# A change to a kernel

A Trainium2 kernel in Tile for eight cores. Each change is traced through the code before it is run; then its result is given, and at the end why.

## The inputs

From the reference program:

~~~python
D_MODEL = 1024
BATCH = 1
SEQ = 512
DEPTH = 2
CHUNK = 64
N_META = 16
SSM_GROUP = 16
SSM_GROUPS = D_MODEL // SSM_GROUP
SSM_STATE = 64
SSM_DT_MIN = 1e-3
SSM_DT_MAX = 1e-1
N_HEADS = 16
N_KV_HEADS = 4
HEAD_DIM = 64
Q_PER_KV = N_HEADS // N_KV_HEADS
WINDOW = 128
WINDOW_CHUNKS = WINDOW // CHUNK
QKV_DIM = (N_HEADS + 2 * N_KV_HEADS) * HEAD_DIM
D_FF = -(-8 * D_MODEL // (3 * 256)) * 256
RMS_EPS = 1e-5
NEG_INF = -1e30
kernel_name = "interleaved_s5_swa_sink_hybrid"
_drawn_inputs = setup_float32
def setup_float32(seed: int = 0) -> dict:
    key = jax.random.key(0)
    ks = jax.random.split(key, 24)
    n_ssm = (DEPTH + 1) // 2
    n_att = DEPTH // 2
    f32 = jnp.float32
    nrm = lambda k, shape, s: jax.random.normal(k, shape, f32) * s
    n_idx = jnp.arange(SSM_STATE, dtype=f32)
    return {
        "x": nrm(ks[0], (BATCH, SEQ, D_MODEL), 1.0),
        "meta_tokens": nrm(ks[1], (N_META, D_MODEL), 1.0),
        "ln_mix": 1.0 + nrm(ks[2], (DEPTH, D_MODEL), 0.02),
        "ln_ffn": 1.0 + nrm(ks[3], (DEPTH, D_MODEL), 0.02),
        "ssm_lam_re": -0.5 + nrm(ks[4], (n_ssm, SSM_GROUPS, SSM_STATE), 0.01),
        "ssm_lam_im": math.pi * n_idx[None, None, :] + nrm(ks[5], (n_ssm, SSM_GROUPS, SSM_STATE), 0.01),
        "ssm_log_dt": jax.random.uniform(ks[6], (n_ssm, SSM_GROUPS), f32,
                                         minval=math.log(SSM_DT_MIN), maxval=math.log(SSM_DT_MAX)),
        "ssm_b_re": nrm(ks[7], (n_ssm, SSM_GROUPS, SSM_STATE, SSM_GROUP), (2 * SSM_GROUP) ** -0.5),
        "ssm_b_im": nrm(ks[8], (n_ssm, SSM_GROUPS, SSM_STATE, SSM_GROUP), (2 * SSM_GROUP) ** -0.5),
        "ssm_c_re": nrm(ks[9], (n_ssm, SSM_GROUPS, SSM_GROUP, SSM_STATE), SSM_STATE ** -0.5),
        "ssm_c_im": nrm(ks[10], (n_ssm, SSM_GROUPS, SSM_GROUP, SSM_STATE), SSM_STATE ** -0.5),
        "ssm_d": nrm(ks[11], (n_ssm, D_MODEL), 1.0),
        "ssm_w_glu_a": nrm(ks[12], (n_ssm, D_MODEL, D_MODEL), D_MODEL ** -0.5),
        "ssm_w_glu_b": nrm(ks[13], (n_ssm, D_MODEL, D_MODEL), D_MODEL ** -0.5),
        "attn_w_qkv": nrm(ks[14], (n_att, D_MODEL, QKV_DIM), D_MODEL ** -0.5),
        "attn_b_qkv": nrm(ks[15], (n_att, QKV_DIM), 0.02),
        "attn_sinks": nrm(ks[16], (n_att, N_HEADS), 0.5),
        "attn_w_o": nrm(ks[17], (n_att, N_HEADS * HEAD_DIM, D_MODEL), (N_HEADS * HEAD_DIM) ** -0.5),
        "attn_b_o": nrm(ks[18], (n_att, D_MODEL), 0.02),
        "ffn_w_gate": nrm(ks[19], (DEPTH, D_MODEL, D_FF), D_MODEL ** -0.5),
        "ffn_w_up": nrm(ks[20], (DEPTH, D_MODEL, D_FF), D_MODEL ** -0.5),
        "ffn_w_down": nrm(ks[21], (DEPTH, D_FF, D_MODEL), D_FF ** -0.5),
        "ln_f": 1.0 + nrm(ks[22], (D_MODEL,), 0.02),
    }
def setup_float32(seed=0):
    import zlib
    import numpy as np
    out = dict(_drawn_inputs(seed))
    spreads = {}
    factors = {'ln_mix': 5.061,
     'ln_ffn': 2.93,
     'ssm_lam_re': 64.0,
     'attn_b_qkv': 2.863,
     'attn_sinks': 64.0,
     'attn_b_o': 19.821,
     'ln_f': 7.964}
    for name, (base, spread) in spreads.items():
        noise = np.random.default_rng([zlib.crc32(name.encode()), seed]).standard_normal(out[name].shape)
        drawn = base * np.exp(spread * noise) if base else spread * noise
        out[name] = __import__('jax').numpy.asarray(drawn.astype(out[name].dtype))
    for name, factor in factors.items():
        out[name] = (out[name] * factor).astype(out[name].dtype)
    return out
def setup_inputs():
    return {k: jnp.asarray(v).astype(jnp.bfloat16) for k, v in setup_float32(0).items()}
~~~

## The kernel

This version passes the check below. Parts that the changes do not touch are left out, as marked.

~~~python
import math
import concourse.bass as bass
from concourse import mybir
ALL = ("core_a", "core_b", "hbm")
G8 = [list(range(8))]
BF = mybir.dt.bfloat16
F32 = mybir.dt.float32
HF = mybir.dt.float16
AF = mybir.ActivationFunctionType
OP = mybir.AluOpType
AX = mybir.AxisListType
D = 1024
T = 8
NCH = 66
TOK = ((0, 144), (144, 128), (272, 128), (400, 128))
DF = 352
EPS = 1e-5
MAGIC = 12582912.0
class Bank:
    def __init__(self, shape, dt, name):
        self.shape, self.dt, self.name, self.t = shape, dt, name, None
    def __call__(self):
        return self.t
class Eng:
    last, all = None, []
    def __init__(self, e):
        self.e = e
    def __getattr__(self, name):
        f = getattr(self.e, name)
        def call(*a, **k):
            Eng.last = f(*a, **k)
            Eng.all.append(Eng.last)
            return Eng.last
        return call
class Op:
    pass
class Sched:
    LAT = 0.13
    ENGS = ("IN", "PE", "ACT", "DVE", "POOL", "SP")
    def __init__(self, psp):
        self.psp, self.ops, self.writer, self.readers, self.m = psp, [], {}, {}, 0
    def __call__(self, eng, cost, outs, ins, fn, dma=0.0):
# ... lines 43 to 134 left out
    def emit(self):
# ... lines 136 to 151 left out
        for op in order:
            for b in op.banks:
                if b.t is None:
                    b.t = self.psp.tile(b.shape, b.dt, name=b.name, tag=f"bank{bank[b]}")
# ... lines 156 to 175 left out
    def replay(self):
# ... lines 177 to 184 left out
        for op in Sched.last:
            for b in op.banks:
                if b.t is None:
                    b.t = self.psp.tile(b.shape, b.dt, name=b.name, tag=f"bank{banks[ids[b]]}")
# ... lines 189 to 205 left out
PLAN = None
# ... lines 207 to 229 left out
PARTS = ((0, 34), (34, 32))
def bc(ap, axis, n):
    ap = ap.unsqueeze(axis)
    shape = list(ap.shape)
    shape[axis] = n
    return ap.to_broadcast(shape)
def kernel(tc, ins, outs):
    nc = tc.nc
    from contextlib import ExitStack
    with ExitStack() as st:
        sb = st.enter_context(tc.sbuf_pool(name="sb", bufs=1))
        ps = st.enter_context(tc.psum_pool(name="ps", bufs=1))
        build(tc, nc, ins, outs[0], sb, ps)
def build(tc, nc, ins, out, sb, psp):
    pe, ve, ac, po, sy = (Eng(e) for e in (nc.tensor, nc.vector, nc.scalar, nc.gpsimd, nc.sync))
    def S(shape, dt, name):
        return sb.tile(shape, dt, name=name)
    def X(shape, dt, name, tag):
        return sb.tile(shape, dt, name=name, tag=tag)
    def tt(eng, o, a, b, op):
        return eng.tensor_tensor(out=o, in0=a, in1=b, op=op)
    def ts(eng, o, a, s1, s2, op0, op1=OP.bypass):
        return eng.tensor_scalar(out=o, in0=a, scalar1=s1, scalar2=s2, op0=op0, op1=op1)
    def stt(o, a, s, b, op0, op1):
        return ve.scalar_tensor_tensor(out=o, in0=a, scalar=s, in1=b, op0=op0, op1=op1)
    def act(o, i, f, **k):
        return ac.activation(out=o, in_=i, func=f, **k)
    def mm(o, l, r, start, stop):
        return pe.matmul(o, l, r, start=start, stop=stop)
    xs = S([NCH, T, 128], BF, "xs")
    lam = S([8, 2, 2, 64], BF, "lam")
    ldt = S([128, 8], BF, "ldt")
    braw = S([128, 8, 16], BF, "braw")
    craw = S([128, 4, 64], BF, "craw")
    rows = S([128, 2, 128], BF, "rows")
    cols = S([128, 8], BF, "cols")
    AGP = "R p f -> S p R f"
    sy.dma_start(out=lam[:, 0], in_=bc(ins["ssm_lam_re"][0], 1, 2))
    sy.dma_start(out=lam[:, 1], in_=bc(ins["ssm_lam_im"][0], 1, 2))
    sy.dma_start(out=xs[2:NCH], in_=ins["x"][0].rearrange("(c t) d -> c t d", t=T))
    ac.dma_start(out=ldt[:], in_=ins["ssm_log_dt"][0].partition_broadcast(128))
    ac.preload_act_table_set("natural_log_exp_and_others")
    ac.dma_start(out=xs[0:2], in_=ins["meta_tokens"].rearrange("(c t) d -> c t d", t=T))
    for i, nm in enumerate(("ssm_b_re", "ssm_b_im")):
        sy.dma_start(out=braw[64 * i:64 * i + 64], in_=ins[nm][0].rearrange("g n p -> n g p"))
    sy.dma_start(out=rows[:, 0], in_=ins["ln_mix"][0].partition_broadcast(128))
    c_src = [ins[nm][0].rearrange("g p n -> (g p) n") for nm in ("ssm_c_re", "ssm_c_im")]
    sy.dma_start(out=craw[:, 0:4:3], in_=bc(c_src[0], 1, 2))
    sy.dma_start(out=craw[:, 1:3], in_=bc(c_src[1], 1, 2))
    sy.dma_start(out=rows[:, 1], in_=ins["ssm_d"][0].partition_broadcast(128))
    wglu = S([128, 2, 8, 128], BF, "wglu")
    wgu = [S([128, 2, 8, 384], BF, f"wgu{l}") for l in range(2)]
    wdn = [S([128, 3, D], BF, f"wdn{l}") for l in range(2)]
    wq = S([128, 8, 128], BF, "wq")
    wkv = S([128, 8, 2, 64], BF, "wkv")
    wo = S([128, 8, 128], BF, "wo")
    lnf = S([32, D], BF, "lnf")
    col = lambda ap: ap.unsqueeze(1)
    pid = sy.partition_id()
    kvo = (pid // 2) * 64
    wide = S([128, 240], BF, "wide")
    po.memset(wide[:], 1.0)
    po.affine_select(out=wide[:], in_=wide[:], pattern=[[-1, 240]], compare_op=OP.is_equal,
                     fill=0.0, base=0, channel_multiplier=1)
    ident = wide[:, 0:128]
    kt = S([128, 17], F32, "kt")
    po.iota(kt[:, 0:9], pattern=[[-1, 9]], base=8, channel_multiplier=0, allow_small_or_imprecise_dtypes=True)
    po.iota(kt[:, 9:17], pattern=[[1, 8]], base=1, channel_multiplier=0, allow_small_or_imprecise_dtypes=True)
    for l in range(2):
        ve.memset(wgu[l][:, :, :, DF:384], 0.0)
        ve.memset(wdn[l][96:128, 2], 0.0)
    halfpi = S([128, 1], F32, "halfpi")
    ve.memset(halfpi[:], math.pi / 2)
    mhalf = S([128, 2], F32, "mhalf")
    ve.memset(mhalf[:], -0.5)
    ones16 = S([128, 128], HF, "ones16")
    ve.memset(ones16[:], 1.0)
    magic = S([128, 1], F32, "magic")
    ve.memset(magic[:], MAGIC)
    epst = S([128, 1], F32, "epst")
    ve.memset(epst[:], EPS)
    nsgn = S([128, 1], F32, "nsgn")
    ve.memset(nsgn[0:64], 1.0)
    ve.memset(nsgn[64:128], -1.0)
    onec = S([128, 128], BF, "onec")
    ve.memset(onec[:], 1.0 / D)
    one8 = S([128, 128], BF, "one8")
    ve.memset(one8[:], 0.0)
    ve.memset(one8[0:8], 1.0)
    blk = S([128, 8], BF, "blk")
    po.memset(blk[:], 1.0 / D)
    po.affine_select(out=blk[:], in_=blk[:], pattern=[[-16, 8]], compare_op=OP.is_ge,
                     fill=0.0, base=0, channel_multiplier=1)
    po.affine_select(out=blk[:], in_=blk[:], pattern=[[16, 8]], compare_op=OP.is_ge,
                     fill=0.0, base=15, channel_multiplier=-1)
    selt8 = S([64, 8], F32, "selt8")
    selt = S([64, 8, 16], F32, "selt")
    ve.tensor_reduce(out=selt8[:], in_=ident[0:64, 0:64].rearrange("k (r t) -> k t r", r=8), axis=AX.X, op=OP.add)
    ve.tensor_copy(selt[:], bc(selt8[:], 2, 16))
    JT = S([128, 128], BF, "JT")
    po.memset(JT[:], 0.0)
    ve.tensor_copy(JT[64:128, 0:64], ident[64:128, 64:128])
    ve.tensor_copy(JT[0:64, 64:128], ident[0:64, 0:64])
    ve.tensor_scalar(out=JT[64:128, 0:64], in0=JT[64:128, 0:64], scalar1=-1.0, scalar2=None, op0=OP.mult, op1=OP.bypass)
    Jm = S([128, 128], HF, "Jm")
    ve.memset(Jm[:], 0.0)
    ve.tensor_scalar(out=Jm[0:64, 64:128], in0=ident[0:64, 0:64], scalar1=-1.0, scalar2=None, op0=OP.mult, op1=OP.bypass)
    ve.tensor_copy(Jm[64:128, 0:64], ident[64:128, 64:128])
    id16 = S([128, 128], HF, "id16")
    ve.tensor_copy(id16[:], ident)
    kr = S([128, NCH], F32, "kr")
    po.iota(kr[:], pattern=[[8, NCH]], base=-8, channel_multiplier=0, allow_small_or_imprecise_dtypes=True)
    skm = S([128, 16], F32, "skm")
    ve.tensor_copy(skm[:], ident[:, 112:128])
    colf = S([128, 8], F32, "colf")
    def hold(dma, ins):
        tc.add_manual_dep(dma.ins, ins.ins.name, mybir.DependencyInfo(mybir.DependencyClass.Sync, mybir.DependencyReason.DATA),
                          reason="paces the loads between the exchanges")
# ... lines 348 to 350 left out
    def Bk(shape, dt, name):
        cnt[0] += 1
        return Bank(shape, dt, f"{name}_{cnt[0]}")
    cPE = lambda n: 0.00052 * n + 0.005
    cA = lambda n: 0.09 + 0.00085 * n
    cD = lambda n: 0.07 + 0.00105 * n
    cD2 = lambda n: 0.07 + 0.00053 * n
    cP = lambda n: 0.1 + 0.0018 * n
    cX = lambda n: 0.0057 * n + 0.05
    def mms(out, pairs, ncol, outs, ins):
        def go():
            ps_, o_ = pairs(), out()
            for i, (l, r) in enumerate(ps_):
                last = mm(o_, l, r, i == 0, i == len(ps_) - 1)
            return last
        o("PE", ncol, outs, ins, go)
    def table(name, keys=("tab",)):
        o("ACT", 1.28, keys, [], lambda: ac.preload_act_table_set(name))
    for k_, t_ in (("lam", 3.0), ("ldt", 2.8), ("xs", 4.2), ("sp", 4.4), ("tab", 2.0), ("braw", 5.0), ("rows", 6.5), ("craw", 6.0)):
        o("IN", t_, [k_], [], lambda: None)
    after = []
    def load(key, dma, dst, src, cost=0.5):
        o("SP", cost, [key], list(after), lambda: sy.dma_start(out=dst, in_=src), dma=dma)
    def load_rows(key, dst, src, dma, step=4):
        for k0 in range(0, 8, step):
            load((key, k0), dma * step / 8, dst[:, k0:k0 + step, 0:src.shape[2]], src[:, k0:k0 + step])
    kp = lambda ap: ap.rearrange("(k p) f -> p k f", p=128)
    keys8 = lambda key: [(key, 0), (key, 4)]
    wqkv = kp(ins["attn_w_qkv"][0])
    bqkv = ins["attn_b_qkv"][0].unsqueeze(1)
    def load_cols():
        for i, nm, l in ((0, "ln_ffn", 0), (1, "ln_mix", 1), (2, "ln_ffn", 1)):
            load(("cols", i), 0.06, cols[:, i:i + 1], col(ins[nm][l]))
        load(("cols", 3), 0.06, cols[:, 3:4], bqkv[bass.ds(pid * 128, 128)])
        for j in range(2):
            h = slice(64 * j, 64 * j + 64)
            load(("cols", 4, j), 0.06, cols[h, 4:5], bqkv[bass.ds(kvo + 1024 + 256 * j, 64)])
            load(("cols", 7, j), 0.06, cols[h, 7:8], ins["attn_sinks"][0:1, j:j + 1].to_broadcast([64, 1]))
        load(("cols", 6), 0.06, cols[:, 6:7], col(ins["attn_b_o"][0]))
    colkeys = [("cols", i) for i in (0, 1, 2, 3, 6)] + [("cols", i, j) for i in (4, 7) for j in range(2)]
    def load_gu(l):
        for i, nm in enumerate(("ffn_w_gate", "ffn_w_up")):
            load_rows(("wgu", l, i), wgu[l][:, i], kp(ins[nm][l]), 2.17)
    def load_dn(l):
        for i in range(2):
            load(("wdn", l, i), 0.8, wdn[l][:, i], ins["ffn_w_down"][l, 128 * i:128 * i + 128])
        load(("wdn", l, 2), 0.6, wdn[l][0:96, 2], ins["ffn_w_down"][l, 256:352])
    def loads0():
        after[:] = ["sp"]
        load_rows(("wglu", 1), wglu[:, 1], kp(ins["ssm_w_glu_b"][0]), 1.46)
        load_cols()
    def loads1():
        after[:] = ["ss0g"]
        load_rows(("wglu", 0), wglu[:, 0], kp(ins["ssm_w_glu_a"][0]), 1.46)
        load_gu(0)
        load_dn(0)
    def loads2():
        after[:] = [("GG", NC - 1)]
        load_rows("wq", wq[:], wqkv[:, :, bass.ds(pid * 128, 128)], 1.46)
        for j in range(2):
            load_rows(("wkv", j), wkv[:, :, j], wqkv[:, :, bass.ds(kvo + 1024 + 256 * j, 64)], 0.73)
        load_rows("wo", wo[:], kp(ins["attn_w_o"][0]), 1.46)
        load_gu(1)
        load_dn(1)
        load("lnf", 0.2, lnf[:], ins["ln_f"][:].partition_broadcast(32))
    NM = len(TOK)
    NT = [n for _, n in TOK]
    M0 = [16 if t == 0 else 0 for t, _ in TOK]
    NR = [n - z for n, z in zip(NT, M0)]
    CH = PARTS
    NC = len(CH)
    part_of = [max(i for i, (c, _) in enumerate(CH) if 8 * c <= t) for t, _ in TOK]
    TRIG = "silu_and_others"
    LNEXP = "natural_log_exp_and_others"
    GELU = "gelu_apprx_tanh_and_others"
    EXPTANH = "exp_and_others"
    plam = Bk([128, 2, 8], BF, "plam")
    lre = S([128, 8], F32, "lre")
    lim = S([128, 8], F32, "lim")
    dtt = S([128, 8], F32, "dtt")
    f1 = S([128, 8], F32, "f1")
    a1 = S([128, 8], F32, "a1")
    am = S([128, 8, 17], F32, "am")
    mag = S([128, 8, 17], F32, "mag")
    ph = S([128, 8, 17], F32, "ph")
    rr = S([128, 8, 17], F32, "rr")
    sn0 = S([128, 8, 17], F32, "sn0")
    cs0 = S([128, 8, 17], F32, "cs0")
    def ltr():
        for i in range(2):
            pe.transpose(plam()[:, i], lam[:, i], wide[0:8, 0:8])
    o("PE", 0.15, [plam], ["lam"], ltr)
    o("ACT", 0.1, ["dtt"], ["ldt", "tab"], lambda: act(dtt[:], ldt[:], AF.Exp))
    o("DVE", 0.08, ["lre"], [plam], lambda: ts(ve, lre[:], plam()[:, 0], -1e-4, None, OP.min))
    o("DVE", 0.08, ["lim"], [plam], lambda: ve.tensor_copy(lim[:], plam()[:, 1]))
    o("DVE", 0.08, ["a1"], ["lre", "dtt"], lambda: tt(ve, a1[:], lre[:], dtt[:], OP.mult))
    o("DVE", 0.08, ["f1"], ["lim", "dtt"], lambda: stt(f1[:], lim[:], 1.0 / (2 * math.pi), dtt[:], OP.mult, OP.mult))
    o("DVE", 0.2, ["am"], ["a1"], lambda: tt(ve, am[:], bc(a1[:], 2, 17), bc(kt[:], 1, 8), OP.mult))
    o("ACT", 0.2, ["mag"], ["am", "tab"], lambda: act(mag[:], am[:], AF.Exp))
    o("DVE", 0.2, ["ph"], ["f1"], lambda: tt(ve, ph[:], bc(f1[:], 2, 17), bc(kt[:], 1, 8), OP.mult))
    o("DVE", 0.21, ["rr"], ["ph"], lambda: stt(rr[:], ph[:], MAGIC, magic[:, 0:1].to_broadcast([128, 8 * 17]).rearrange("p (a b) -> p a b", a=8), OP.add, OP.subtract))
    o("DVE", 0.2, ["ph"], ["ph", "rr"], lambda: tt(ve, ph[:], ph[:], rr[:], OP.subtract))
    table(TRIG)
    o("ACT", 0.2, ["sn0"], ["ph", "tab"], lambda: act(sn0[:], ph[:], AF.Sin, scale=6.283185))
    o("DVE", 0.22, ["rr"], ["ph"], lambda: stt(rr[:], ph[:], -1.0, ph[:], OP.mult, OP.max))
    o("ACT", 0.2, ["cs0"], ["rr", "tab"], lambda: act(cs0[:], rr[:], AF.Sin, scale=-6.283185, bias=halfpi[:]))
    xT = Bk([128, 8, NCH], BF, "xT")
    xg = X([NCH, 8, T, 16], BF, "xg", "gt0")
    xv = xs[:].rearrange("c t (g p) -> c g t p", g=8)
    for h in range(2):
        o("ACT", 0.5, [("xg", h)], ["xs"], lambda h=h: ac.copy(xg[:, 4 * h:4 * h + 4], xv[:, 4 * h:4 * h + 4]))
    def xtr(h):
        for g in range(4 * h, 4 * h + 4):
            pe.transpose(xT()[:, g], xg[:, g].rearrange("c t p -> c (t p)"), wide[0:NCH, 0:NCH])
    for h in range(2):
        o("PE", 0.16, [(xT, h)], [("xg", h)], lambda h=h: xtr(h))
    sq = S([128, 8, NCH], BF, "sq")
    o("ACT", cA(528), ["sq"], [(xT, 0), (xT, 1)], lambda: act(sq[:], xT()[:], AF.Square))
    pss = Bk([8, NCH], F32, "pss")
    mms(lambda: pss()[:], lambda: [(blk[:], sq[:, g]) for g in range(8)], 0.35, [pss], ["sq"])
    ss0 = S([8, NCH], F32, "ss0")
    o("ACT", 0.15, ["ss0"], [pss], lambda: ac.copy(ss0[:], pss()[:]))
    ss0g = S([64, NCH], F32, "ss0g")
    shared, room = [], []
    def send(dst, src, **how):
        i = len(shared)
        shared.append(dst)
        def go():
            cc = room[0]
            inc = cc.remote_dma_broadcast_einops(dst, src, remote_sem=cc.sems[i], **how)
            cc.wait_inc(cc.sems[i], inc, acquire=[dst])
        return go
    ssx = send(ss0g[:], ss0[:], repeat="R p f -> S (R p) f")
# ... lines 484 to 494 left out
    LL = S([128, 2, 8, 17], F32, "LL")
# ... lines 496 to 500 left out
    def ffun():
        qr, qi = (bc(bc(q_[:], 2, 8), 1, 2) for q_ in (qre, qim))
        tt(ve, dif[:], LL[:, :, :, 0:8], LL[:, :, :, 1:9], OP.subtract)
        tt(ve, P1[:], dif[:], qr, OP.mult)
        tt(ve, P2[:], dif[:], qi, OP.mult)
        tt(ve, Fre[:], P1[:, 0], P2[:, 1], OP.add)
        tt(ve, Fim[:], P1[:, 1], P2[:, 0], OP.subtract)
    o("DVE", 1.1, ["F"], ["qre", "qim", "Lre", "Lim"], ffun)
    gain = rows[:, 0].rearrange("p (g c) -> p g c", g=8)
    BA = S([128, 8, 16], F32, "BA")
    BB = S([128, 8, 16], F32, "BB")
# ... lines 512 to 516 left out
    CA = S([128, 8, 16], F32, "CA")
    CB = S([128, 8, 16], F32, "CB")
    C16 = S([128, 8, 16], HF, "C16")
    def ctr():
        for i in range(2):
            pe.transpose(pc()[:, i], craw[:, 2 * i:2 * i + 2].rearrange("p a n -> p (a n)"), ident)
# ... lines 523 to 527 left out
    def dgf():
        tt(po, dgk[:], rows[:, 0].rearrange("p (g c) -> p g c", g=8), rows[:, 1].rearrange("p (g c) -> p g c", g=8), OP.mult)
        return tt(po, dgk[:], dgk[:], bc(skm[:], 1, 8), OP.mult)
# ... lines 531 to 544 left out
        def wtr(pw=pw, hf=hf):
            for i in range(4):
                g = hf * 4 + i
                mm(pw()[:, i], W1[:, g].rearrange("n t p -> n (t p)"), ident, True, False)
                mm(pw()[:, i], W2[:, g].rearrange("n t p -> n (t p)"), ident, False, True)
        o("PE", 0.53, [pw], [("W1", hf), ("W2", hf)], wtr)
        o("ACT", cA(512), [("Wst", hf)], [pw], lambda pw=pw, gs=gs: ac.copy(Wst[:, gs], pw()[:]))
        o("DVE", cD(256), [("Wsw", hf, 0)], [pw], lambda pw=pw, gs=gs: ve.tensor_copy(Wsw[:, gs, 0:64], pw()[:, :, 64:128]))
        o("ACT", cA(256), [("Wsw", hf, 1)], [pw],
          lambda pw=pw, gs=gs: ac.mul(out=Wsw[:, gs, 64:128], in_=pw()[:, :, 0:64], mul=-1.0))
        def kfun(hf=hf):
            for i in range(4):
                g = hf * 4 + i
                mm(pg()[:, g], W1[:, g].rearrange("n t p -> n (t p)"), C16[:, g], True, False)
                mm(pg()[:, g], W2[:, g].rearrange("n t p -> n (t p)"), C16[:, g], False, True)
# ... lines 560 to 562 left out
    M = S([128, 8, T, 16], HF, "M")
    for hf in range(2):
        pm = Bk([128, 4, 8, 16], F32, "pm")
        def mfun(hf=hf, pm=pm):
            for i in range(4):
                t = hf * 4 + i
                mm(pm()[:, i], wide[:, 16 * (7 - t):16 * (7 - t) + 128], K16[:], True, True)
# ... lines 570 to 572 left out
            o("DVE", cD(512), [("M", hf)], [pm], lambda pm=pm, tsl=tsl: ve.tensor_copy(M[:, :, tsl], pm()[:].rearrange("p t g c -> p g t c")))
# ... lines 574 to 577 left out
    E = S([128, 8, T, 16], HF, "E")
    EJ = S([128, 8, T, 16], HF, "EJ")
# ... lines 580 to 588 left out
        mms(lambda pj=pj: pj()[:], lambda fl2=fl2: [(Jm[:], fl2(E))], cPE(512), [pj], [("E", hf)])
# ... lines 590 to 595 left out
    o("DVE", cD(528), ["rrr"], ["phr"], lambda: stt(rrr[:], phr[:], MAGIC, magic[:, 0:1].to_broadcast([128, 8 * NCH]).rearrange("p (a b) -> p a b", a=8), OP.add, OP.subtract))
    o("POOL", cP(528), ["phr"], ["phr", "rrr"], lambda: tt(po, phr[:], phr[:], rrr[:], OP.subtract))
    o("ACT", cA(528), ["sn"], ["phr", "tab"], lambda: act(sn[:], phr[:], AF.Sin, scale=6.283185))
    o("ACT", cA(528), ["rrr"], ["phr", "tab"], lambda: act(rrr[:], phr[:], AF.Abs))
    o("ACT", cA(528), ["cs"], ["rrr", "tab"], lambda: act(cs[:], rrr[:], AF.Sin, scale=-6.283185, bias=halfpi[:]))
    WD = [n + 1 if m < NC - 1 else n for m, (_, n) in enumerate(CH)]
    rate = []
    for m in range(NC):
        r = S([128, 8, WD[m]], F32, f"rate{m}")
        po.memset(r[:, :, 0:1], 0.0)
        rate.append(r)
        o("POOL", 0.4, [("rate", m)], ["mag", ("W2", 0)],
          lambda r=r, m=m: po.tensor_copy(r[:, :, 1:WD[m]], mag[:, :, 16:17].to_broadcast([128, 8, WD[m] - 1])))
    table(LNEXP)
    prs0 = Bk([128, NCH], F32, "prs0")
    rs0 = S([128, NCH], F32, "rs0")
    u = S([128, 8, NCH], HF, "u")
    mms(lambda: prs0()[:], lambda: [(selt[:].rearrange("k t p -> k (t p)"), ss0g[:])], 0.08, [prs0], ["ss0g"])
    o("ACT", 0.15, ["rs0"], [prs0, "tab"], lambda: act(rs0[:], prs0()[:], AF.Ln, bias=epst[:]))
    o("ACT", 0.15, ["rs0"], ["rs0", "tab"], lambda: act(rs0[:], rs0[:], AF.Exp, scale=-0.5))
    for m in range(NC):
        sl = slice(CH[m][0], CH[m][0] + CH[m][1])
        o("DVE", cD(8 * CH[m][1]), [("u", m)], [(xT, 0), (xT, 1), "rs0"],
          lambda sl=sl: tt(ve, u[:, :, sl], xT()[:, :, sl], bc(rs0[:, sl], 1, 8), OP.mult))
    table(GELU, ("tab", "tanh"))
    carry = [None]
    gsend = [None] * NC
    def ssm(m):
# ... lines 624 to 630 left out
        def pin(p, w):
            for g in range(8):
                mm(p()[:, g], w[:, g], u[:, g, c0:c0 + wd - 1], True, True)
        o("PE", 0.3, [p1], wk_ + [("u", m)], lambda: pin(p1, Wst))
        o("PE", 0.3, [p2], wk2_ + [("u", m)], lambda: pin(p2, Wsw))
        cst, snt = cs[:, :, c0:c0 + wd], sn[:, :, c0:c0 + wd]
        b = X([128, 8, wd], F32, f"b{m}", f"Yb{m}")
        b2 = X([128, 8, wd - 1], F32, f"b2{m}", f"Yc{m}")
        s = S([128, 8, wd], F32, f"s{m}")
        w = 8 * (wd - 1)
        o("DVE", cD(w), [("b", m)], [p1, "cs"], lambda: tt(ve, b[:, :, 1:wd], p1()[:], cst[:, :, 1:wd], OP.mult))
        o("DVE", cD(w), [("b2", m)], [p2, "sn"], lambda: tt(ve, b2[:], p2()[:], snt[:, :, 1:wd], OP.mult))
        o("DVE", cD(w), [("b", m)], [("b", m), ("b2", m)], lambda: tt(ve, b[:, :, 1:wd], b[:, :, 1:wd], b2[:], OP.add))
        if m == 0:
            o("DVE", 0.08, [("b0", m)], [], lambda: ve.memset(b[:, :, 0:1], 0.0))
        else:
            pc_, sp = carry[0], carry[1]
            o("DVE", 0.08, [("b0", m)], [("s", m - 1)], lambda: ve.tensor_copy(b[:, :, 0:1], sp[:, :, pc_:pc_ + 1]))
        fl = lambda t_: t_[:].rearrange("p g c -> p (g c)")
        o("DVE", 0.1 + 0.0021 * 8 * wd, [("s", m)], [("b", m), ("b0", m), ("rate", m)],
          lambda: ve.tensor_tensor_scan(out=fl(s), data0=fl(rate[m]), data1=fl(b), initial=0.0, op0=OP.mult, op1=OP.add))
        if len(carry) < 2:
            carry.append(None)
        carry[0], carry[1] = n, s
        q1 = S([128, 8, n], HF, f"q1{m}")
        q2 = S([128, 8, n], HF, f"q2{m}")
        o("DVE", cD(8 * n), [("q1", m)], [("s", m), "cs"], lambda: tt(ve, q1[:], s[:, :, 0:n], cst[:, :, 0:n], OP.mult))
        o("DVE", cD(8 * n), [("q2", m)], [("s", m), "sn"], lambda: tt(ve, q2[:], s[:, :, 0:n], snt[:, :, 0:n], OP.mult))
        gl = X([n, T, 8, 16], HF, f"gl{m}", f"ob{m - 1}" if m else "gl0")
        for k in range(2):
            py = Bk([n, 4, T, 16], F32, "py")
            def yfun(l, r, at, py=py, k=k):
                for i in range(4):
                    g = k * 4 + i
                    last = mm(py()[:, i], l(g), r[:, g], at == 0 and i == 0, at == 2 and i == 3)
                return last
            o("PE", 0.3, [py], [("u", m), ("M", 0), ("M", 1)], lambda f=yfun: f(lambda g: u[:, g, c0:c0 + n], M, 0))
            o("PE", 0.3, [py], [("q1", m), ("E", k)], lambda f=yfun: f(lambda g: q1[:, g], E, 1))
            o("PE", 0.3, [py], [("q2", m), ("EJ", k)], lambda f=yfun: f(lambda g: q2[:, g], EJ, 2))
            o("ACT", cA(512), [("gl", m, k)], [py, "tab"],
              lambda py=py, k=k: act(gl[:, :, k * 4:k * 4 + 4].rearrange("p t g c -> p g t c"), py()[:], AF.Gelu_apprx_tanh))
        pt = Bk([128, T, n], HF, "pt")
        def gtr():
            for t in range(T):
                pe.transpose(pt()[:, t], gl[:, t], id16[0:n, 0:n])
        o("PE", 0.16, [pt], [("gl", m, 0), ("gl", m, 1)], gtr)
        gsend[m] = S([128, n, T], HF, f"gs{m}")
        o("DVE", cD(8 * n), [("gs", m)], [pt], lambda: ve.tensor_copy(gsend[m][:], pt()[:].rearrange("p t c -> p c t")))
    h0 = S([128, NCH, T], BF, "h0")
    def resid0():
        o.m = 0
        hT = Bk([128, T, NCH], BF, "hT")
        def htr():
            for t in range(T):
                pe.transpose(hT()[:, t], xs[:, t], wide[0:NCH, 0:NCH])
        o("PE", 0.5, [hT], ["xs"], htr)
        o("ACT", cA(528), ["h0"], [hT], lambda: ac.copy(h0[:], hT()[:].rearrange("p t c -> p c t")))
    def exchange(m, dst, src, pat, how, outs, ins, n):
        go = send(dst(), src(), **{how: pat})
        o("POOL", 0.15, outs, ins, go, dma=cX(n))
    base = {}
    def TB(shape, dt, name, tag=None):
        if tag is None or tag[:2] not in ("X0", "X1", "X4"):
            return X(shape, dt, name, tag) if tag else S(shape, dt, name)
        if tag not in base:
            base[tag] = S([128, 8 * NT[int(tag[2:])]], HF, tag)
        v = base[tag][:, 0:shape[1] * shape[2]]
        return (v.bitcast(dt) if dt != HF else v).rearrange("p (a b) -> p a b", a=shape[1])
    kT = S([128, 528], HF, "kT")
    vT = S([128, 528], HF, "vT")
    vm = S([128, 128], HF, "vm")
    po.memset(vm[:], 0.0)
    dup = S([128, 2, 64], HF, "dup")
    ve.tensor_copy(dup[:], bc(id16[:, 64:128], 1, 2))
    sink = colf[:, 7:8]
    qb = []
    for m in range(NM):
        qb.append(S([128, NR[m] // 64, 128], HF, f"qb{m}"))
        po.memset(qb[m][:], 0.0)
    selp = S([128, 48], HF, "selp")
    po.memset(selp[:], 0.0)
    self32 = S([128, 16], F32, "self32")
    ve.tensor_reduce(out=self32[:], in_=ident.rearrange("k (r p) -> k p r", r=8), axis=AX.X, op=OP.add)
    ve.tensor_copy(selp[:, 16:32], self32[:])
    vpid = ve.partition_id()
    gt_ = [X([128, 3, NT[m]], F32, f"gt{m}", f"gt{m}") for m in range(NM)]
    th_ = [X([128, 3, NT[m]], F32, f"th{m}", f"th{m}") for m in range(NM)]
    G = lambda m: (gt_[m], ("gt", m))
    TH = lambda m: (th_[m], ("th", m))
    h1, h2, h3, hg, rt_, R_, a_ = ([None] * NM for _ in range(7))
    gg_ = [None] * NC
    def send_g(m):
        n = 8 * CH[m][1]
        gg_[m] = gg = S([128, 8, n], HF, f"gg{m}")
        exchange(o.m, lambda: gg[:], lambda: gsend[m][:].rearrange("p c t -> p (c t)"), AGP, "repeat", [("GG", m)], [("gs", m)], n)
    def glu(m):
        o.m = m
        t0_, n = TOK[m]
        gg = gg_[part_of[m]]
        kg = ("GG", part_of[m])
        g0 = t0_ - TOK[part_of.index(part_of[m])][0]
        pa = Bk([128, n], F32, "pa")
        pb = Bk([128, n], F32, "pb")
        for i, p in ((1, pb), (0, pa)):
            mms(lambda p=p: p()[:], lambda i=i: [(wglu[:, i, k], gg[:, k, g0:g0 + n]) for k in range(8)], 8 * cPE(n), [p], [kg] + keys8(("wglu", i)))
        th, tk = TH(m)
        gt, gk = G(m)
        th, gt = th[:, 0], gt[:, 0]
        o("ACT", cA(n), [tk], [pb, "tanh"], lambda: act(th[:], pb()[:], AF.Tanh, scale=0.5))
        o("DVE", cD(n), [gk], [pa, tk], lambda: stt(gt[:], th[:], 1.0, pa()[:], OP.add, OP.mult))
        h1[m] = X([128, n], F32, f"h1{m}", f"h13{m}")
        o("DVE", cD(n), [("h1", m)], [gk, "h0"],
          lambda: stt(h1[m][:], gt[:], 0.5, h0[:, t0_ // 8:(t0_ + n) // 8].rearrange("p c t -> p (c t)"), OP.mult, OP.add))
    def send_h(m, res, rk, lncol, key, n):
        o.m = m
        ck = "a" if key == "c" else key
        hs = X([128, n], HF, f"hs{key}{m}", f"hs{ck}{m}")
        s2 = X([128, n], BF, f"s2{key}{m}", f"s2{ck}{m}")
        ss = S([1, n], BF, f"ss{key}{m}")
        xt = dict(a=1, b=3, c=1)[key]
        hg[m] = g = TB([128, 8, n], HF, f"hg{key}{m}", f"X{xt}{m}")
        nt = -(-n // 128)
        q = S([128, 128 * nt], BF, f"sg{key}{m}")
        po.memset(q[:], 0.0)
        o("DVE", cD2(n), [("hs", key, m)], [rk, "colf"], lambda: ts(ve, hs[:], res[:], colf[:, lncol:lncol + 1], None, OP.mult))
        exchange(m, lambda: g[:], lambda: hs[:], AGP, "repeat", [(f"X{xt}", m)], [("hs", key, m)], n)
        o("ACT", cA(n), [("s2", key, m)], [rk], lambda: act(s2[:], res[:], AF.Square))
        pr = Bk([128, n], F32, "pr")
        mms(lambda: pr()[:], lambda: [(onec[:], s2[:])], cPE(n), [pr], [("s2", key, m)])
        o("ACT", cA(n), [("ss", key, m)], [pr], lambda: ac.copy(ss[:], pr()[0:1]))
        exchange(m, lambda: q[0:8, 0:n], lambda: ss[:], "R p f -> S (R p) f", "repeat", [("sg", m)], [("ss", key, m)], 1)
        prk = Bk([128, nt], F32, "prk")
        rt = S([128, nt], F32, f"rt{key}{m}")
        dg = X([128, nt, 128], HF, f"dg{key}{m}", f"dg{m}")
        pR = Bk([128, n], F32, "pR")
        R = X([128, n], F32, f"R{key}{m}", f"R{ck}{m}")
# ... lines 767 to 769 left out
        def rsum():
            for j in range(nt):
                mm(prk()[:, j:j + 1], q[:, 128 * j:128 * j + 128], one8[:, 0:1], True, True)
        o("PE", 0.06 * nt, [prk], [("sg", m)], rsum)
        o("DVE", 0.07, [kt_], [prk], lambda: ts(ve, rt[:], prk()[:], EPS, None, OP.add))
        o("POOL", 0.35 + 0.16 * nt, [kt_], [kt_], lambda: tt(po, rt[:], rt[:], mhalf[:, 0:nt], OP.pow))
        def diag():
            for j in range(nt):
                act(dg[:, j], id16[:], AF.Copy, scale=rt[:, j:j + 1])
        o("ACT", cA(128) * nt, [("dg", m)], [kt_], diag)
        def spread():
            for j in range(nt):
                w_ = min(128, n - 128 * j)
                mm(pR()[:, 128 * j:128 * j + w_], ones16[:], dg[:, j, 0:w_], True, True)
# ... lines 784 to 790 left out
        R, kR = R_[m]
# ... lines 792 to 811 left out
        rcv = TB([128, 8, n], HF, f"rcv{m}", f"X4{m}")
# ... lines 813 to 822 left out
                o("DVE", cD(nr_ * n), [("X2", m, i)], ks, lambda o_=o_, pd=pd: ve.tensor_copy(o_, pd()[:]))
# ... lines 824 to 829 left out
        R, kR = R_[m]
# ... lines 831 to 842 left out
        t0_, n = TOK[m]
        m0, nr = M0[m], NR[m]
        nc_ = nr // 64
        g = hg[m]
        R, kR = R_[m]
# ... lines 848 to 870 left out
    def attn(m):
        o.m = m
        nr = NR[m]
# ... lines 874 to 878 left out
        def vt():
            for i, c in enumerate(cs_):
                t_ = 16 + 64 * max(c - 1, 0)
                mm(pvw()[:, i], vT[:, t_:t_ + 128], vd, True, True)
            if m == 0:
                mm(pvw()[:, nc_], vT[:, 0:128], vd, True, True)
        near = sorted({chunk_m[max(c - 1, 0)] for c in cs_} | {m})
        o("PE", (nc_ + (m == 0)) * 0.067, [pvw], [("vT", i) for i in near], vt)
        def vcopy():
            ve.tensor_copy(vw[:], pvw()[:, 0:nc_])
            if m == 0:
                ve.tensor_copy(vm[0:16], pvw()[0:16, nc_])
# ... lines 891 to 894 left out
        for pr_ in range(npair):
# ... lines 896 to 908 left out
            def scores(sc=sc, cc_=cc_, pr_=pr_):
                for i, c in enumerate(cc_):
                    lq = qb[m][:, 2 * pr_ + i]
                    if c < 2:
                        w_ = 80 if c == 0 else 144
                        mm(sc()[:, i, 0:w_], lq, kT[:, 0:w_], True, True)
                    else:
                        mm(sc()[:, i, 0:16], lq, kT[:, 0:16], True, True)
                        mm(sc()[:, i, 16:144], lq, kT[:, 16 + 64 * (c - 1):16 + 64 * (c + 1)], True, True)
            near = sorted({chunk_m[max(c - 1, 0)] for c in cc_} | {0})
            o("PE", 0.17, [sc], [("qb", m, 0), ("qb", m, 1)] + [("kT", i, j) for i in near for j in range(2)], scores)
            def rowmax(sc=sc, nk=nk, mx=mx, nm=nm):
                if nk[0] < 144:
                    ve.tensor_reduce(out=mx[:, 0:1], in_=sc()[:, 0, 0:80], axis=AX.X, op=OP.max)
                    ve.tensor_reduce(out=mx[:, 1:2], in_=sc()[:, 1], axis=AX.X, op=OP.max)
                else:
                    ve.tensor_reduce(out=mx[:], in_=sc()[:], axis=AX.X, op=OP.max)
                ts(ve, mx[:], mx[:], 0.125, sink, OP.mult, OP.max)
                ts(ve, nm[:], mx[:], -1.0, None, OP.mult)
            o("DVE", 0.8, [("nm", tg)], [sc], rowmax)
            def expo(sc=sc, nk=nk, nm=nm, p_=p_, l_=l_, es=es):
                for i in range(2):
                    act(p_[:, i, 0:nk[i]], sc()[:, i, 0:nk[i]], AF.Exp, scale=0.125, bias=nm[:, i:i + 1],
                        accum_out=l_[:, i:i + 1])
                act(es[:], nm[:], AF.Exp, bias=sink)
            o("ACT", 1.0, [("p", tg), ("l", tg)], [("nm", tg), sc, "tab"], expo)
            def norm(p_=p_, l_=l_, es=es, nk=nk):
                tt(ve, l_[:], l_[:], es[:], OP.add)
                ve.reciprocal(l_[:], l_[:])
                for i in range(2):
                    ts(ve, p_[:, i, 0:nk[i]], p_[:, i, 0:nk[i]], l_[:, i:i + 1], None, OP.mult)
            o("DVE", 0.75, [("p", tg)], [("p", tg), ("l", tg)], norm)
            ptw = Bk([128, 4, 128], HF, "ptw")
            def ptrans(p_=p_, ptw=ptw):
                for i in range(2):
                    pe.transpose(ptw()[:, i], p_[:, i, 16:144], id16[:])
                for i in range(2):
                    pe.transpose(ptw()[:, 2 + i], p_[:, i, 0:128], id16[:])
            o("PE", 0.27, [ptw], [("p", tg)], ptrans)
            o("ACT", cA(256), [("pT", tg)], [ptw], lambda pT=pT, ptw=ptw: ac.copy(pT[:], ptw()[:, 0:2]))
            o("DVE", cD(256), [("pTm", tg)], [ptw], lambda pTm=pTm, ptw=ptw: ve.tensor_copy(pTm[:], ptw()[:, 2:4]))
            def pv(pT=pT, pTm=pTm, pr_=pr_):
                for i in range(2):
                    o_ = po_()[:, 2 * pr_ + i]
                    mm(o_, vw[:, 2 * pr_ + i], pT[:, i], True, False)
                    mm(o_, vm[:], pTm[:, i], False, True)
            o("PE", 0.27, [(po_, pr_)], [("pT", tg), ("pTm", tg), ("vw", m), "vm"], pv)
        pvs = [(po_, i) for i in range(npair)]
        o("DVE", cD(nr), [("oT", m, 0)], pvs, lambda: ve.tensor_copy(oT[0:64], po_()[0:64, :, 0:64]))
        o("ACT", cA(nr), [("oT", m, 1)], pvs, lambda: ac.copy(oT[64:128], po_()[64:128, :, 64:128]))
        og = TB([128, 8, nr], HF, f"og{m}", f"X0{m}")
        exchange(m, lambda: og[:], lambda: oT[:].rearrange("p c q -> p (c q)"), AGP, "repeat", [("X0", m)],
                 [("oT", m, 0), ("oT", m, 1)], nr)
        pw_ = Bk([128, nr], F32, "pwo")
        mms(lambda: pw_()[:], lambda: [(wo[:, k], og[:, k]) for k in range(8)], 8 * cPE(nr), [pw_], [("X0", m)] + keys8("wo"))
        h3[m] = X([128, nr], F32, f"h3{m}", f"h13{m}")
        o("DVE", cD(nr), [("h3", m)], [pw_, ("h2", m)],
          lambda: stt(h3[m][:], pw_()[:], colf[:, 6:7], h2[m][:, M0[m]:NT[m]], OP.add, OP.add))
    def tail(m):
        o.m = m
        nr = NR[m]
        nt = nr // 128
        hb = S([128, nr], HF, f"h3b{m}")
        o("ACT", cA(nr), [("hb", m)], [("h3", m)], lambda: ac.copy(hb[:], h3[m][:]))
        pt = Bk([128, nt, 128], HF, "prt")
        def rtr():
            for tl in range(nt):
                pe.transpose(pt()[:, tl], hb[:, tl * 128:tl * 128 + 128], id16[:])
        o("PE", 0.1 * nt, [pt], [("hb", m)], rtr)
        resT = S([128, nt, 128], HF, f"resT{m}")
        o("DVE", cD(nr), [("resT", m)], [pt], lambda: ve.tensor_copy(resT[:], pt()[:]))
        rt, kt_ = rt_[m]
        a = a_[m]
        ka = [("act", m)]
        part = TB([128, nt, 8, 128], HF, f"fpart{m}", f"X2{m}")
        for tl in range(nt):
            for ch in range(2):
                pd = Bk([128, 4, 128], F32, "pdn")
                mms(lambda pd=pd: pd()[:],
                    lambda tl=tl, ch=ch: [(a[:, f, tl * 128:tl * 128 + 128], wdn[1][:, f, ch * 512:ch * 512 + 512])
                                          for f in range(3)], 3 * cPE(512), [pd], ka + [("wdn", 1, f) for f in range(3)])
                o_ = part[:, tl, ch * 4:ch * 4 + 4]
                rc = rt[:, tl:tl + 1]
                if ch:
                    o("DVE", cD(512), [("X2", m, tl, ch)], [pd, kt_],
                      lambda o_=o_, pd=pd, rc=rc: ts(ve, o_, pd()[:], rc, None, OP.mult))
                else:
                    o("ACT", cA(512), [("X2", m, tl, ch)], [pd, kt_],
                      lambda o_=o_, pd=pd, rc=rc: act(o_, pd()[:], AF.Copy, scale=rc))
        def addres():
            mine = part[:, :, bass.ds(vpid, 1)].rearrange("p t a b -> p t (a b)")
            tt(ve, mine, mine, resT[:], OP.add)
        pk_ = [("X2", m, tl, ch) for tl in range(nt) for ch in range(2)]
        o("DVE", cD2(nr) + 0.1, pk_, pk_ + [("resT", m)], addres)
        rcv = TB([128, nt, 1024], HF, f"frcv{m}", f"X4{m}")
        exchange(m, lambda: rcv[:].rearrange("p a b -> p (a b)"), lambda: part[:].rearrange("p a r b -> p (a r b)"),
                 "R (S p) f -> S (R p) f", "rearrange", [("X4", m)], pk_, nr)
        np_ = 16 * nt
        fs = S([np_, 4], F32, f"fs{m}")
        ob = X([np_, 2, 512], BF, f"ob{m}", f"ob{m % 2}")
        pfs = []
        for ch in range(2):
            pf = Bk([np_, 512], F32, "pf")
            pfs.append(pf)
            junk = X([np_, 512], BF, f"junk{m}{ch}", ("gl0", "junk1")[ch])
            mms(lambda pf=pf: pf()[:], lambda ch=ch: [(selp[:, 16 - 16 * tl:16 - 16 * tl + np_], rcv[:, tl, ch * 512:ch * 512 + 512])
                                                     for tl in range(nt)], nt * cPE(512), [pf], [("X4", m)])
            o("ACT", cA(512), [("fs", m, ch)], [pf],
              lambda ch=ch, pf=pf, junk=junk: act(junk[:], pf()[:], AF.Square, accum_out=fs[:, ch:ch + 1]))
        o("DVE", 0.1, [("fs", m, 2)], [("fs", m, 0), ("fs", m, 1)], lambda: tt(ve, fs[:, 2:3], fs[:, 0:1], fs[:, 1:2], OP.add))
        o("DVE", 0.1, [("fs", m, 3)], [("fs", m, 2)],
          lambda: ts(ve, fs[:, 3:4], fs[:, 2:3], 1.0 / D, EPS, OP.mult, OP.add))
        o("POOL", 0.51, [("fs", m, 3)], [("fs", m, 3)], lambda: tt(po, fs[:, 3:4], fs[:, 3:4], mhalf[0:np_, 0:1], OP.pow))
        for ch in range(2):
            o("DVE", cD(512), [("ob", m, ch)], [pfs[ch], ("fs", m, 3), "lnf"],
              lambda ch=ch: stt(ob[:, ch], pfs[ch]()[:], fs[:, 3:4], lnf[0:np_, ch * 512:ch * 512 + 512], OP.mult, OP.mult))
        fo = TB([128, nt, 1024], BF, f"fo{m}", f"X0{m}")
        for tl in range(nt):
            exchange(m, lambda tl=tl: fo[:, tl], lambda tl=tl: ob[16 * tl:16 * tl + 16].rearrange("p a b -> p (a b)"),
                     "R p f -> S (R p) f", "repeat", [("X0", m, tl)], [("ob", m, 0), ("ob", m, 1), ("X0", m)], nr // nt)
        def store():
            for tl in range(nt):
                t0_ = TOK[m][0] + M0[m] - 16 + 128 * tl
                (sy, ac)[tl].dma_start(out=out[0, t0_:t0_ + 128], in_=fo[:, tl])
        o("POOL", 0.01, [("out", m)], [("X0", m, tl) for tl in range(nt)], store)
    def colcopy():
        ve.tensor_copy(colf[:, 0:5], cols[:, 0:5])
        ve.tensor_copy(colf[:, 6:8], cols[:, 6:8])
    o("DVE", 0.2, ["colf"], colkeys, colcopy)
    resid0()
    for m in range(NC):
        ssm(m)
        send_g(m)
    table(EXPTANH)
    hk = [None] * NM
    for m in range(NM):
        glu(m)
        hk[m] = send_h(m, h1[m], ("h1", m), 0, "a", NT[m])
    loads2()
    for m in range(NM):
        up(m, 0, hk[m], NT[m])
        down0(m)
        hk[m] = send_h(m, h2[m], ("h2", m), 1, "b", NT[m])
    for m in range(NM):
        qkv(m, hk[m])
        attn(m)
        hk[m] = send_h(m, h3[m], ("h3", m), 2, "c", NR[m])
    for m in range(NM):
        up(m, 1, hk[m], NR[m])
        tail(m)
    ET = mybir.EngineType
    with tc.collective(replica_groups=G8, shared_outs=shared, sems=len(shared)) as cc:
        room.append(cc)
        with tc.manual_schedule(engines={ET.PE, ET.Activation, ET.DVE, ET.SP, ET.Pool}):
            o.emit()
~~~

## The check

Each version is built for the chip and then run in the instruction-level simulator with its race detector on. The run must end, and the outputs must be finite and agree with the reference within bounds. A version can fail by a data race, a semaphore race, a deadlock, NaN or inf, wrong values, a read of memory that it has not written, or a refusal by the build. The simulator fills memory that was never written with NaN and refuses most reads of bytes that still belong to an earlier tile. Tile gives a tile its slot at its first write; tiles of one tag take their slots in the order in which the code first writes them, while other ready work may be reordered; a deadlock over slots is found when the kernel is built. The race detector takes semaphore waits and drains, with what follows from them, as order. Queue order serves between TensorE's matmuls and transposes, except in the row-tile case below; on another engine it does not order a compute instruction's write after an earlier compute instruction's read, whatever the distance. It also counts as data races, when nothing orders them, two engines on one PSUM bank and 32-partition quadrant, reads included; two matmuls from different row tiles of one tiling mode into one bank and quadrant; and two Pool instructions in which different Q7 cores both read or both write the same 16 partitions, the cores being counted from each operand's start partition. A wait on an engine's compute instruction covers its earlier compute instructions. Most reads of SBUF or PSUM bytes last written under another tensor's name are refused, padding included.

## Change 1, to the kernel above

~~~diff
--- before.py
+++ after.py
@@ -283,7 +283,7 @@
     wq = S([128, 8, 128], BF, "wq")
     wkv = S([128, 8, 2, 64], BF, "wkv")
     wo = S([128, 8, 128], BF, "wo")
-    lnf = S([32, D], BF, "lnf")
+    lnf = S([8, 128], BF, "lnf")
     col = lambda ap: ap.unsqueeze(1)
     pid = sy.partition_id()
     kvo = (pid // 2) * 64
@@ -412,7 +412,10 @@
         load_rows("wo", wo[:], kp(ins["attn_w_o"][0]), 1.46)
         load_gu(1)
         load_dn(1)
-        load("lnf", 0.2, lnf[:], ins["ln_f"][:].partition_broadcast(32))
+        load("lnf", 0.06, lnf[:], ins["ln_f"][:].rearrange("(k c) -> k c", k=8))
+        plnf = Bk([128, 8], BF, "plnf")
+        o("PE", 0.07, [plnf], ["lnf"], lambda: pe.transpose(plnf()[:], lnf[:], wide[0:8, 0:8]))
+        o("DVE", 0.08, ["lnfT"], [plnf], lambda: ve.tensor_copy(lnfT[:], plnf()[:]))
     NM = len(TOK)
     NT = [n for _, n in TOK]
     M0 = [16 if t == 0 else 0 for t, _ in TOK]
@@ -656,7 +659,7 @@
         q2 = S([128, 8, n], HF, f"q2{m}")
         o("DVE", cD(8 * n), [("q1", m)], [("s", m), "cs"], lambda: tt(ve, q1[:], s[:, :, 0:n], cst[:, :, 0:n], OP.mult))
         o("DVE", cD(8 * n), [("q2", m)], [("s", m), "sn"], lambda: tt(ve, q2[:], s[:, :, 0:n], snt[:, :, 0:n], OP.mult))
-        gl = X([n, T, 8, 16], HF, f"gl{m}", f"ob{m - 1}" if m else "gl0")
+        gl = X([n, T, 8, 16], HF, f"gl{m}", f"gl{m}")
         for k in range(2):
             py = Bk([n, 4, T, 16], F32, "py")
             def yfun(l, r, at, py=py, k=k):
@@ -707,12 +710,14 @@
     for m in range(NM):
         qb.append(S([128, NR[m] // 64, 128], HF, f"qb{m}"))
         po.memset(qb[m][:], 0.0)
-    selp = S([128, 48], HF, "selp")
-    po.memset(selp[:], 0.0)
+    selp = S([128, 16], HF, "selp")
     self32 = S([128, 16], F32, "self32")
     ve.tensor_reduce(out=self32[:], in_=ident.rearrange("k (r p) -> k p r", r=8), axis=AX.X, op=OP.add)
-    ve.tensor_copy(selp[:, 16:32], self32[:])
+    ve.tensor_copy(selp[:], self32[:])
     vpid = ve.partition_id()
+    lnfT = S([128, 8], F32, "lnfT")
+    selk = S([16, 8, 16], F32, "selk")
+    ve.tensor_copy(selk[:], bc(ident[0:16, 0:16], 1, 8))
     gt_ = [X([128, 3, NT[m]], F32, f"gt{m}", f"gt{m}") for m in range(NM)]
     th_ = [X([128, 3, NT[m]], F32, f"th{m}", f"th{m}") for m in range(NM)]
     G = lambda m: (gt_[m], ("gt", m))
@@ -1003,34 +1008,40 @@
         rcv = TB([128, nt, 1024], HF, f"frcv{m}", f"X4{m}")
         exchange(m, lambda: rcv[:].rearrange("p a b -> p (a b)"), lambda: part[:].rearrange("p a r b -> p (a r b)"),
                  "R (S p) f -> S (R p) f", "rearrange", [("X4", m)], pk_, nr)
-        np_ = 16 * nt
-        fs = S([np_, 4], F32, f"fs{m}")
-        ob = X([np_, 2, 512], BF, f"ob{m}", f"ob{m % 2}")
-        pfs = []
-        for ch in range(2):
-            pf = Bk([np_, 512], F32, "pf")
-            pfs.append(pf)
-            junk = X([np_, 512], BF, f"junk{m}{ch}", ("gl0", "junk1")[ch])
-            mms(lambda pf=pf: pf()[:], lambda ch=ch: [(selp[:, 16 - 16 * tl:16 - 16 * tl + np_], rcv[:, tl, ch * 512:ch * 512 + 512])
-                                                     for tl in range(nt)], nt * cPE(512), [pf], [("X4", m)])
-            o("ACT", cA(512), [("fs", m, ch)], [pf],
-              lambda ch=ch, pf=pf, junk=junk: act(junk[:], pf()[:], AF.Square, accum_out=fs[:, ch:ch + 1]))
-        o("DVE", 0.1, [("fs", m, 2)], [("fs", m, 0), ("fs", m, 1)], lambda: tt(ve, fs[:, 2:3], fs[:, 0:1], fs[:, 1:2], OP.add))
-        o("DVE", 0.1, [("fs", m, 3)], [("fs", m, 2)],
-          lambda: ts(ve, fs[:, 3:4], fs[:, 2:3], 1.0 / D, EPS, OP.mult, OP.add))
-        o("POOL", 0.51, [("fs", m, 3)], [("fs", m, 3)], lambda: tt(po, fs[:, 3:4], fs[:, 3:4], mhalf[0:np_, 0:1], OP.pow))
-        for ch in range(2):
-            o("DVE", cD(512), [("ob", m, ch)], [pfs[ch], ("fs", m, 3), "lnf"],
-              lambda ch=ch: stt(ob[:, ch], pfs[ch]()[:], fs[:, 3:4], lnf[0:np_, ch * 512:ch * 512 + 512], OP.mult, OP.mult))
-        fo = TB([128, nt, 1024], BF, f"fo{m}", f"X0{m}")
-        for tl in range(nt):
-            exchange(m, lambda tl=tl: fo[:, tl], lambda tl=tl: ob[16 * tl:16 * tl + 16].rearrange("p a b -> p (a b)"),
-                     "R p f -> S (R p) f", "repeat", [("X0", m, tl)], [("ob", m, 0), ("ob", m, 1), ("X0", m)], nr // nt)
+        ftag = ("gl0", "junk1")[m % 2]
+        pf = Bk([128, 8, 16], F32, "pf")
+        def fsum():
+            for k in range(8):
+                mm(pf()[:, k], rcv[:, 0, 128 * k:128 * k + 128], selp[:], True, True)
+        o("PE", 0.5, [pf], [("X6", m)], fsum)
+        fsq = S([128, 8, 16], BF, f"fsq{m}")
+        o("ACT", cA(128), [("fsq", m)], [pf], lambda: act(fsq[:], pf()[:], AF.Square))
+        fx = S([128, 8, 16], HF, f"fx{m}")
+        o("DVE", cD(128), [("fx", m)], [pf, "lnfT"], lambda: tt(ve, fx[:], pf()[:], bc(lnfT[:], 2, 16), OP.mult))
+        prf = Bk([16, 1], F32, "prf")
+        def rsq():
+            for k in range(8):
+                mm(prf()[:], fsq[:, k], onec[:, 0:1], k == 0, k == 7)
+        o("PE", 0.4, [prf], [("fsq", m)], rsq)
+        frt = S([16, 1], F32, f"frt{m}")
+        o("DVE", 0.07, [("frt", m)], [prf], lambda: ts(ve, frt[:], prf()[:], EPS, None, OP.add))
+        o("POOL", 0.51, [("frt", m)], [("frt", m)], lambda: tt(po, frt[:], frt[:], mhalf[0:16, 0:1], OP.pow))
+        prr = Bk([128, 1], F32, "prr")
+        mms(lambda: prr()[:], lambda: [(selk[:].rearrange("t k p -> t (k p)"), frt[:])], 0.1, [prr], [("frt", m)])
+        fr = S([128, 1], F32, f"fr{m}")
+        o("DVE", 0.07, [("fr", m)], [prr], lambda: ve.tensor_copy(fr[:], prr()[:]))
+        pft = Bk([128, 128], HF, "pft")
+        o("PE", 0.07, [pft], [("fx", m)], lambda: pe.transpose(pft()[:], fx[:].rearrange("c k t -> c (k t)"), id16[:]))
+        ob = S([128, 128], BF, f"ob{m}")
+        o("ACT", cA(128), [("ob", m)], [pft, ("fr", m)], lambda: act(ob[:], pft()[:], AF.Copy, scale=fr[:]))
+        fo = TB([128, 8, 128], BF, f"fo{m}", f"X0{m}")
+        exchange(m, lambda: fo, lambda: ob[:], AGP, "repeat", [("X0", m)], [("ob", m)], nr)
         def store():
-            for tl in range(nt):
-                t0_ = TOK[m][0] + M0[m] - 16 + 128 * tl
-                (sy, ac)[tl].dma_start(out=out[0, t0_:t0_ + 128], in_=fo[:, tl])
-        o("POOL", 0.01, [("out", m)], [("X0", m, tl) for tl in range(nt)], store)
+            t0_ = TOK[m][0] + M0[m] - 16
+            dst = out[0, t0_:t0_ + 128].rearrange("(r p) (k c) -> k p r c", r=8, k=8)
+            for k in range(8):
+                (sy, ac)[k % 2].dma_start(out=dst[k], in_=fo[16 * k:16 * k + 16])
+        o("POOL", 0.01, [("out", m)], [("X0", m)], store)
     def colcopy():
         ve.tensor_copy(colf[:, 0:5], cols[:, 0:5])
         ve.tensor_copy(colf[:, 6:8], cols[:, 6:8])
~~~

### Trace

1. The diff, hunk by hunk.
 - `lnf` shrinks from [32, 1024] to [8, 128] BF.
 - `loads2` loads it as `(k c) -> k c`, transposes it into bank `plnf` [128, 8] BF, and copies it to `lnfT`.
 - `gl` for part 1 moves from tag `ob0` to tag `gl1`.
 - `selp` becomes [128, 16] HF with no memset. `lnfT` [128, 8] F32 and `selk` [16, 8, 16] F32 are new.
 - The end of `tail` is rewritten. It has banks `pf`, `prf`, `prr`, `pft`, tiles `fsq`, `fx`, `frt`, `fr`, `ob`, one exchange into `fo`, and eight store DMAs per token group. The scheduler keys include ("X6", m), ("fsq", m), ("fx", m), ("frt", m), ("fr", m), ("ob", m) and ("X0", m).

2. `lnf`. The source has 1024 elements, so `k=8` gives [8, 128], matching the tile. `pe.transpose(plnf()[:], lnf[:], wide[0:8, 0:8])` takes 8 partitions and 128 columns to [128, 8] in BF. `wide` holds ones where column equals partition, so its 8x8 corner is the identity. The output is BF like its input, with an even count at unit step, so the PE transpose's pairing of 2-byte slots is harmless. `lnfT[c, k]` is then ln_f[128k + c]. The name `lnfT` is bound in `build` before the call `loads2()` runs, so the closure resolves.

3. `gl`. Can its new tag leave a slot waiting or the space exceeded? `gl1` is [32, 8, 8, 16] HF, 2048 bytes, on its own tag with one tile. The old `ob0` tag costs 2048 bytes too and is gone. `ob1` (2048), `junk1` (1024) and most of `lnf` (1792) also go. The additions are `selk` 512, `lnfT` 32, and four each of `fsq`, `fx` and `ob` at 256, in all 3072, plus small columns. Growth is not positive by these widths. `ftag` is assigned and never used, so no tile shares `gl0` now. Closed.

4. `selp`. `self32[k, p]` sums identity columns with the same p over r, so it is 1 where k mod 16 = p. `ve.tensor_copy(selp[:], self32[:])` fills all 16 columns, so dropping the memset leaves nothing unwritten. The only reader now uses `selp[:]`. `selk[t, k, p]` is 1 where t = p, for all eight k.

5. Arithmetic in `tail`, assuming `rcv` holds the exchanged data. NR is 128 for every m (144 - 16 for m = 0), so `nt` = 1.
 - For k = 0, 3 and 7, `mm(pf()[:, k], rcv[:, 0, 128k:128k+128], selp[:], True, True)` reads columns 0, 384 and 896 onward. It gives [128, 16], value [c, t] = sum over R of rcv[16R + t, 128k + c]. `pf` is 512 bytes in one bank, and each matmul is a complete group, so clearing the bank's bits each time loses nothing.
 - `rsq` contracts `fsq[:, k]` [128, 16] with `onec[:, 0:1]`, which is 1/1024, from k = 0 start to k = 7 stop, giving the mean square in [16, 1].
 - EPS is added on DVE. The power runs on Pool over SBUF operands only, as it must because Pool cannot touch PSUM.
 - `prr` multiplies `selk` [16, 128] by `frt` [16, 1], both F32, and row 16k + t receives frt[t].
 - `pft` transposes `fx` [128, (k t)] HF with `id16` HF, so row 16k + t has columns c. `act(ob[:], pft()[:], AF.Copy, scale=fr[:])` scales it by the right row value.

6. Layout of the result. The earlier pattern `"R (S p) f -> S (R p) f"` gives core S tokens 16S + p. `AGP` puts core R's `ob` at `fo[:, R]`, so `fo[16k + p, R, c]` is token 16R + p, feature 128k + c. `dst` is `(r p) (k c) -> k p r c`, and `dst[k]` has shape [16, 8, 128], equal to `fo[16 * k:16 * k + 16]`. For k = 0 and 7 that is partitions 0-15 and 112-127. The eight DMAs write disjoint features. The DMAs start on SP and ACT, both HWDGE and without a cast. The mapping closes.

7. Who orders `fsum` after the data has arrived? The exchange is printed as context: `"R (S p) f -> S (R p) f", "rearrange", [("X4", m)], pk_, nr)`, so its out key is ("X4", m). The removed matmul had `[pf], [("X4", m)]`. The new one is `o("PE", 0.5, [pf], [("X6", m)], fsum)`. Does anything write ("X6", m)? Printed exchanges write ("GG", m), `(f"X{xt}", m)` with xt 1 or 3, ("sg", m), ("X0", m) and ("X4", m). Local copies write ("X2", ...). No printed op writes X6. Parts of `down0` and `qkv` are left out, but even a writer there would precede this exchange and would not be this exchange.

8. Consequence in the scheduler. The `ins` list is how an op declares its predecessors, since `go` and `fsum` are deferred closures that run only in `o.emit()`. `__call__`, `plan` and the sorting in `emit` are left out. What is printed is `for op in order:`, an order made by the scheduler rather than the order of the calls. With no predecessor, `fsum` has no data input to wait for and needs only PE time and a bank. PE is idle at the start, because its first work `ltr` waits for "lam" at 3.0. A cost-driven placement can put all four `fsum` ops there.

9. Could Tile repair this? Its dependencies come from the traced accesses. A read traced before the exchange is followed by the exchange as a write after a read, and receives no wait on the later data. `rcv` comes from `TB(..., f"X4{m}")`, a view of `base["X40"]` for m = 0, of 8*144 HF. This storage is first filled by the layer-0 exchange in `down0`. If `fsum` is emitted before that, it reads a tile no instruction has written, which holds NaN fill. If it is emitted between the layer-0 exchange and the final one, it reads layer-0 partial sums under the same base, giving finite wrong values. Only an order that happens to place it after the final exchange is right.

10. Does the lost edge spread? `fsq`, `fx`, `prf`, `ob` and the final exchange hang on `pf` and its results. `fx` also needs `lnfT`, which waits for the `loads2` load after ("GG", 1). The final exchange writes `fo` in the X0 storage. ("X0", m) in its outs names the storage that `og` uses, but the cross-core argument that peers have finished `og` rested on having received X4, and that is lost too. This could race, but it comes after the early read.

11. Weighing. The layout, shapes, dtypes and space hold. The fault is the key ("X6", m) where the exchange publishes ("X4", m). The missing edge is certain. The exact symptom depends on the unseen ordering. An unconstrained PE op on an idle engine is most likely to be placed before any write of the X4 storage, so a read of unwritten memory is forecast first. Stale layer-0 values are second, and a build refusal over a key with no writer is third.

Verdict before the run: it reads memory that it has not written, or goes out of bounds (chance of passing: 5 in 100).

### Result

The version read memory that it had not written, or went out of bounds.

~~~text
concourse.bass_interp.WorkerFailure: Worker process crashed during simulation: 1 (exit code 1), 2 (exit code 1), 3 (exit code 1), 4 (exit code 1), 5 (exit code 1), 6 (exit code 1), 7 (exit code 1), 8 (exit code 1)
Worker 1 raised RuntimeError: Attempt to read data for sbuf tensor X40_323 (id: 165) accessed memory that's uninitialized
(The other workers' errors are in this exception's `raised`, and on stderr.)
~~~

## Trying a fix

Steps 7 to 9 found it: `X40_323` is the storage behind `rcv` for m = 0, and `fsum`, keyed on the unwritten ("X6", m), read it too early. The repair must name ("X4", m), which the exchange publishes. No other printed line uses X6.

~~~diff
--- before.py
+++ after.py
@@ -1014,5 +1014,5 @@
             for k in range(8):
                 mm(pf()[:, k], rcv[:, 0, 128 * k:128 * k + 128], selp[:], True, True)
-        o("PE", 0.5, [pf], [("X6", m)], fsum)
+        o("PE", 0.5, [pf], [("X4", m)], fsum)
         fsq = S([128, 8, 16], BF, f"fsq{m}")
         o("ACT", cA(128), [("fsq", m)], [pf], lambda: act(fsq[:], pf()[:], AF.Square))
~~~

With ("X4", m) as its input, `fsum` is emitted after the final exchange, so its read waits for that exchange's count. The send into the X0 storage again follows the arrival of every peer's X4 data, hence their reads of `og`. Slots and sizes stay the same. What remains is a second fault hidden by the early stop, in the new layout or in bank placement; the shapes and the token mapping close on paper, so a pass is likely. Chance of passing: 88 in 100.

The patched version passed the check.

The pass confirms that the one key was the fault, and the new layout, transposes and stores agree with the reference in the simulator; the patched version was not run on a chip. The patch cures the fault. It restores the edge that the removed matmul had, adds no order beyond it and keeps the whole change. The printed code shows no second place to mend. The lines that turn a key into an order, in `__call__` and `emit`, are left out; that this key puts `fsum` after the exchange is read from the calls and borne out by the pass.

## Why change 1 failed

The deciding rule is read from the printed calls, since the body of `__call__` is left out: the keys are how an op names its predecessors, and the closures run inside `o.emit()`, in the order that the scheduler chose. Before the change, the matmul into `pf` listed ("X4", m). With that key the read is traced after the send, and the wait declared with `acquire=[dst]` covers it. On a chip the matmul would take leftover SBUF bytes, with nothing to make it wait for the peers' data.

The trace in hindsight. The forecast was right, and for the real cause. Step 7 decided it by comparing the exchange's key with the reader's; steps 8 and 9 carried it to a read before the first write. The early placement in step 8 rested on the left-out `plan` and `emit` lines, and step 9's account of who first fills the X4 storage rested on the partly left-out `down0`. The result settles both alternatives in step 11: the build did not refuse the key without a writer, and the read met unwritten bytes rather than layer-0 values.

To carry over. When a change rewrites the consumer of an exchange in a kernel whose own scheduler orders deferred closures by keys, match every input key against the out key of the op that writes those bytes. A key with no writer lets the read be emitted before the data exists.
